# A change to a kernel

A Trainium2 kernel in raw Bass. Each change is traced through the code before it is run; then its result is given, and at the end why.

## The inputs

From the reference program:

~~~python
D_MODEL = 1024
BATCH = 1
SEQ = 256
DEPTH = 1
D_MIX = D_MODEL
D_CONV = D_MIX // 2
CONV_GROUPS = 8
D_GLA = D_MIX - D_CONV
GLA_HEADS = 4
HEAD_V = D_GLA // GLA_HEADS
HEAD_K = HEAD_V // 2
D_GLA_K = GLA_HEADS * HEAD_K
GATE_RANK = 16
GATE_NORMALIZER = 16.0
CHUNK = 64
D_FF = 2816
CONV_WIDTH = 3
EPS = 1e-6
SPLIT_SIZES = (D_CONV, D_CONV, D_CONV,
               D_GLA_K, D_GLA_K, D_GLA, D_GLA,
               GATE_RANK, GATE_RANK)
D_IN = sum(SPLIT_SIZES)
QBLK = 128
P_DIM = 256
MLA_HEADS = 8
Q_LORA = 256
KV_LORA = 128
NOPE_D = 64
ROPE_D = 32
V_D = 64
ROPE_THETA = 10000.0
ML_HEADS = 4
ML_HD = 128
ML_W = ML_HEADS * ML_HD
CONV_K = 4
MIX_W = MLA_HEADS * V_D + ML_W
IN_W = Q_LORA + KV_LORA + ROPE_D + ML_W + ML_W + ML_HEADS + ML_HEADS
N_GROUPS = 4
EXPERTS_PER_GROUP = 8
N_EXPERTS = N_GROUPS * EXPERTS_PER_GROUP
TOP_K = 2
D_EXPERT = 256
MOE_BLK = 128
_drawn_inputs = setup_inputs
def setup_inputs(seed=0):
    out = dict(first_inputs(seed))
    for name, value in second_inputs(seed + 1).items():
        if name != "x":
            out[name + "_2"] = value
    return out
def setup_inputs(seed=0):
    import zlib
    import numpy as np
    out = dict(_drawn_inputs(seed))
    spreads = {}
    factors = {'gate_bias_fwd': 2.871,
     'gate_bias_bwd': 2.804,
     'q_norm_g_2': 8.0,
     'kv_norm_g_2': 7.984,
     'conv_b_2': 3.882,
     'b_igate_2': 64.0,
     'mh_norm_g_2': 13.791,
     'ml_skip_2': 24.863,
     'b_router_group_2': 64.0,
     'b_router_expert_2': 42.057,
     'norm_ple_g_2': 64.0,
     'norm_ffn_g_2': 6.189}
    for name, (base, spread) in spreads.items():
        noise = np.random.default_rng([zlib.crc32(name.encode()), seed]).standard_normal(out[name].shape)
        drawn = base * np.exp(spread * noise) if base else spread * noise
        out[name] = jnp.asarray(drawn.astype(out[name].dtype))
    for name, factor in factors.items():
        out[name] = (out[name] * factor).astype(out[name].dtype)
    return out
~~~

## The kernel

This version passes the check below. Parts that the changes do not touch are left out, as marked.

~~~python
from contextlib import ExitStack
import numpy as np
import concourse.bass as bass
from concourse import mybir
F32 = mybir.dt.float32
F32R = mybir.dt.float32r
BF16 = mybir.dt.bfloat16
I32 = mybir.dt.int32
ALU = mybir.AluOpType
ACT = mybir.ActivationFunctionType
AX = mybir.AxisListType.X
P = 128
SEQ = 256
TB = SEQ // P
D = 1024
KD = D // P
EPS = 1e-6
# ... lines 18 to 23 left out
NT = D_FF // P
NPAIR = NT // 2
# ... lines 26 to 35 left out
COLS = 4
CAP = P // COLS
# ... lines 38 to 42 left out
UNIT = 4096
# ... lines 44 to 47 left out
ROWS = (("norm_mix_pre", 8), ("norm_ffn_pre", 8), ("conv_a", 12), ("gate_bias_fwd", 2), ("gate_bias_bwd", 2),
        ("gla_head_norm", 1), ("norm_mix_g_2", 8), ("q_norm_g_2", 2), ("kv_norm_g_2", 1), ("conv_w_2", 16),
        ("conv_b_2", 4), ("mh_norm_g_2", 4), ("ml_skip_2", 4), ("norm_ffn_g_2", 8), ("norm_ple_g_2", 8))
def build(nc, a, out):
    with ExitStack() as ctx:
        sems = {}
        STEPS = {
# ... lines 55 to 61 stand in the diff
            "act_mix1": (("lr_ready", 1), ("q_ready", 1), ("ln_ready", 1), ("k_ready", 1), ("v_ready", 2),
                         ("exp_ready", 4), ("gc_ready", 2), ("kot_ready", 2), ("gb_ready", 2),
                         ("osq_ready", 1), ("ostd_ready", 1), ("sgo_ready", 2)),
            "act_mix2": (("cstd_ready", 1), ("gln_ready", 1), ("cs_ready", 2), ("xm_ready", 2), ("sz_ready", 2),
# ... lines 66 to 83 left out
        def sig(name):
            name = shared[name][0] if name in shared else name
            if name not in sems:
                sems[name] = ctx.enter_context(nc.semaphore(name))
            return sems[name]
        def sb(name, shape, dt=F32):
            return ctx.enter_context(nc.sbuf_tensor(name, shape, dt))
        ps = ctx.enter_context(nc.psum_tensor("ps", [P, 8, 512], F32))
        x_tok = sb("x_tok", [P, TB, D])
        hh_at = -(-nc.sbuf_base // 32) * 32
        hh = sb("hh", [P, 2 * TB * D])
        hn = hh[:, 0:TB * D].rearrange("p (b d) -> p b d", b=TB)
        hT = hh[:, TB * D:2 * TB * D].rearrange("p (k t) -> p k t", k=KD)
        W_at = -(-nc.sbuf_base // 32) * 32
        W = sb("W", [P, SLOTS * UNIT])
        junk_at = -(-nc.sbuf_base // 32) * 32
        junk = sb("junk", [P, D])
        gbc = sb("gbc", [P, D])
        ident = sb("ident", [P, P])
        ones = sb("ones", [P, P])
        zb = sb("zb", [P, 512], BF16)
        mask2 = sb("mask2", [P, 2, P])
        epsc = sb("epsc", [P, 1])
        prow = sb("prow", [P, P])
        par = sb("par", [P, P])
        stat = sb("stat", [P, 64])
        small = sb("small", [P, 48])
        cw = sb("cw", [P, 132])[:]
# ... lines 112 to 130 left out
        def v3(t, a_):
            return t.rearrange("p (a b) -> p a b", a=a_)
# ... lines 133 to 176 left out
        invrow = take(32)
        wif = v3(take(64), KD)
        cwp = [take(12) for _ in range(2)]
# ... lines 180 to 188 left out
        frow3 = hn[0:44, 0, 0:3 * P].rearrange("r (t c) -> r t c", t=3)
# ... lines 190 to 192 left out
        uact = [v3(take(512), 2) for _ in range(2)]
        gact = [v3(take(512), 2) for _ in range(2)]
        cgt = [v3(take(512), 2) for _ in range(2)]
        cvt = [v3(take(512), 2) for _ in range(2)]
        KEEP = off[0]
        assert (arena_at // 4 + KEEP) % 8 == 0
        w_up_hl = [v4(t, 4, KD) for t in split_pair("w_up", arena_at, KEEP, 4096)]
# ... lines 200 to 205 stand in the diff
        sinT = take(256)
        region = take(1536)
        krw = v3(region[:, 0:256], KD)
        uqw = region[:, 256:768].rearrange("p (k h c) -> p k h c", k=2, h=A_HEADS)
# ... lines 210 to 285 left out
        def par_c(name, i, n=1):
            c = col[name] + i
            return par[:, c:c + n]
# ... lines 289 to 317 left out
        U = [W[:, s * UNIT:(s + 1) * UNIT].rearrange("p (k g n) -> p k g n", k=KD, g=2) for s in (2, 3)]
        DN = [W[:, 4 * UNIT + s * 2048:4 * UNIT + (s + 1) * 2048].rearrange("p (i n) -> p i n", i=2) for s in (0, 1)]
        KV_AT = (((5, 0), (1, 0), (5, 256)), ((0, 0), (6, 0), (0, 256)))
# ... lines 321 to 483 left out
        def _(act):
            def link(ins, count=[0]):
                count[0] += 1
                ins.then_inc(sig("act_chain"), 1)
                act.wait_ge(sig("act_chain"), count[0])
            act.dma_start(prow[0:NROW, :], a["rows"]).then_inc(sig("rows_landed"), 16)
            act.dma_start(frow3, a["conv_ffn"][0].rearrange("t (r c) -> r t c", c=P)).then_inc(sig("frow_landed"), 16)
            def norm(r, halves=range(TB)):
                for b in halves:
                    if r == 0:
                        act.wait_ge(sig("x_landed"), 32)
                    else:
                        act.wait_ge(sig("x_ready"), 2 * (r - 1) + b + 1)
                    link(act.activation(junk[:], x_tok[:, b, :], ACT.Square, scale=D ** -0.5,
                                        accum_out=stat[:, 4 * r + b:4 * r + b + 1]))
                    if r == 0 and b == 0:
# ... lines 500 to 513 stand in the diff
            for j in range(4):
                b, h = divmod(j, 2)
                act.wait_ge(sig("hT_ready"), j + 1)
                o = (slice(None), slice(4 * h, 4 * h + 4), slice(b * P, b * P + P))
                act.copy(h1[0][o], hT[o]).then_inc(sig("h1_high"), 1)
            def round_panel(n, chunks=range(4)):
# ... lines 520 to 522 left out
                for c in chunks:
                    act.copy(piece(panel_hl(n)[0], n, c), piece(panel(n), n, c)).then_inc(sig("dense_high"), 1)
            round_panel(0)
            act.wait_ge(sig("lr_done"), at("lr_done", 1))
            act.copy(lr[0:48], ps[0:48, 2, 0:SEQ]).then_inc(sig("lr_ready"), 1)
            round_panel(1)
            act.wait_ge(sig("q_done"), at("q_done", 1))
            act.mul(qT, ps[:, 3, :], 0.125).then_inc(sig("q_ready"), 1)
# ... lines 531 to 533 left out
            act.activation(t1, t1, ACT.Ln, bias=1.0).then_inc(sig("ln_ready"), 1)
            act.wait_ge(sig("k_done"), at("k_done", 1))
            act.copy(kT, ps[:, 6, :]).then_inc(sig("k_ready"), 1)
            round_panel(2)
            for b in range(TB):
                act.wait_ge(sig("v_done"), at("v_done", b + 1))
                act.copy(v_tok[:, b, :], ps[:, (7, 2)[b], :]).then_inc(sig("v_ready"), 1)
            act.wait_ge(sig("cum_ready"), at("cum_ready", 1))
            act.activation(E1, cum, ACT.Exp, scale=1.0 / 16).then_inc(sig("exp_ready"), 1)
            act.activation(E2, cum, ACT.Exp, scale=-1.0 / 16).then_inc(sig("exp_ready"), 1)
            act.activation(dec, tot, ACT.Exp, scale=1.0 / 16).then_inc(sig("exp_ready"), 1)
            act.wait_ge(sig("rest_ready"), 1)
            act.activation(tmp, tmp, ACT.Exp, scale=1.0 / 16).then_inc(sig("exp_ready"), 1)
            round_panel(3)
            for h in range(2):
                act.wait_ge(sig("gc_done"), at("gc_done", h + 1))
                act.copy(gcT[:, 2 * h:2 * h + 2, :], ps[:, 3 + h, :]).then_inc(sig("gc_ready"), 1)
            round_panel(4)
            for b in range(TB):
                act.wait_ge(sig("kot_done"), at("kot_done", b + 1))
                act.copy(kot[:, b], ps[:, b, :]).then_inc(sig("kot_ready"), 1)
            round_panel(5)
            for h in range(2):
                act.wait_ge(sig("gb_done"), at("gb_done", h + 1))
                act.copy(gbT[:, 2 * h:2 * h + 2, :], ps[:, 2 + h, :]).then_inc(sig("gb_ready"), 1)
            round_panel(6, (0, 1))
            act.wait_ge(sig("o_done"), at("o_done", 2))
            act.activation(osq, ps[:, 6:8, :], ACT.Square).then_inc(sig("osq_ready"), 1)
            act.wait_ge(sig("ya_ready"), at("ya_ready", 1))
            act.copy(y1[0][:, 0:4, :], yT[:, 0:4, :]).then_inc(sig("y1_high"), 1)
            act.wait_ge(sig("oms_ready"), at("oms_ready", 1))
            act.activation(stat[:, 28:36], stat[:, 20:28], ACT.Sqrt, scale=1.0 / P, bias=epsc[:]).then_inc(sig("ostd_ready"), 1)
            round_panel(6, (2, 3))
# ... lines 567 to 572 stand in the diff
                act.wait_ge(sig("yb_ready"), at("yb_ready", b + 1))
# ... lines 574 to 594 stand in the diff
                act.wait_ge(sig("up_used"), p * 4 + 4)
                act.wait_ge(sig("cw_ready"), p + 1)
                if not (isinstance(p, int) and p == 0):
                    act.wait_ge(sig("uact_ready"), p)
# ... lines 599 to 605 stand in the diff
                    if not (isinstance(p, int) and p == 0):
                        act.wait_ge(sig("down_used"), p * 2 + i)
                    act.copy(w_dn_hl[0][:, i], DN[q][:, i]).then_inc(sig("down_high"), 1)
                act.wait_ge(sig("tap_done"), p * 8 + 9)
                act.activation(gact[q], cgt[q], ACT.Silu).then_inc(sig("gact_ready"), 1)
                act.wait_ge(sig("uact_ready"), p + 2)
                act.copy(uact_hl[0][:, q], uact[q]).then_inc(sig("uact_high"), 1)
            act.wait_ge(sig("x_ready"), 2)
            split_up(0, 0, 0)
            conv_mlp(0, 0, 0)
            with act.Fori(0, NPAIR // 2 - 1) as i:
# ... lines 617 to 625 stand in the diff
                    c = 48 + 2 * b + (o > 0)
                    link(act.activation(junk[:, 0:n], ps[:, 2 + b, o:o + n], ACT.Square, scale=float(n) ** -0.5,
                                        accum_out=stat[:, c:c + 1]))
            act.activation(stat[:, 48:52], stat[:, 48:52], ACT.Sqrt, bias=epsc[:]).then_inc(sig("cstd_ready"), 1)
            act.wait_ge(sig("gz_ready"), at("gz_ready", 2))
            link(act.activation(gat[0:4, 2, :], gat[0:4, 1, :], ACT.Abs))
            link(act.activation(gat[0:4, 2, :], gat[0:4, 2, :], ACT.Exp, scale=-1.0))
            act.activation(gat[0:4, 2, :], gat[0:4, 2, :], ACT.Ln, bias=1.0).then_inc(sig("gln_ready"), 1)
            act.wait_ge(sig("ang_ready"), 1)
            act.activation(cosT[64:96, :], cosT[64:96, :], ACT.Sin).then_inc(sig("cs_ready"), 1)
            act.activation(sinT[64:96, :], sinT[64:96, :], ACT.Sin, scale=sgn[64:96, :]).then_inc(sig("cs_ready"), 1)
            for h in range(2):
                act.wait_ge(sig("xm_done"), at("xm_done", h + 1))
                act.copy(xmT[:, 2 * h:2 * h + 2, 3:259], v3(ps[:, 6 + h, :], 2)).then_inc(sig("xm_ready"), 1)
            for h in range(2):
                act.wait_ge(sig("z2_done"), at("z2_done", h + 1))
                act.activation(szT[:, 2 * h:2 * h + 2, :], v3(ps[:, 2 + h, :], 2), ACT.Silu).then_inc(sig("sz_ready"), 1)
            for h in range(M_HEADS):
                act.wait_ge(sig("conv2_done"), at("conv2_done", h + 1))
                act.activation(xcT[:, h, :], xcT[:, h, :], ACT.Silu, bias=par_c("conv_b_2", h)).then_inc(sig("xc_ready"), 1)
            for hp in range(4):
                act.wait_ge(sig("qa_done"), at("qa_done", hp + 1))
                act.copy(qTa[0:64, 2 * hp:2 * hp + 2, :], v3(ps[0:64, 2 * (hp % 2), :], 2)).then_inc(sig("qn_ready"), 1)
            for hp in range(4):
                act.wait_ge(sig("ka_done"), at("ka_done", hp + 1))
                act.copy(kTa[0:64, 2 * hp:2 * hp + 2, :], v3(ps[0:64, 4 + hp, :], 2)).then_inc(sig("kn_ready"), 1)
            for b in range(TB):
                act.wait_ge(sig("v2_done"), at("v2_done", b + 1))
                act.copy(v2[:, b, :], ps[:, b, :]).then_inc(sig("v2_ready"), 1)
            act.wait_ge(sig("ucol_ready"), at("ucol_ready", 1))
            act.activation(ufl, ufl, ACT.Exp, scale=-1.0).then_inc(sig("floor_ready"), 1)
# ... lines 657 to 668 left out
            for i in range(2 * 4 + 2):
                if i < 8:
# ... lines 671 to 673 left out
                    for hh in range(2):
                        act.activation(sP[i % 2][:, hh, 0:nk], sP[i % 2][:, hh, 0:nk], ACT.Exp,
                                       bias=amx[i % 2][:, hh:hh + 1], accum_out=asum[i % 2][:, hh:hh + 1])\
# ... lines 677 to 719 left out
            for b in range(TB):
                act.wait_ge(sig("rple_ready"), b + 1)
                for half in range(2):
                    act.wait_ge(sig("pg_done"), 2 * b + half + 1)
                    act.activation(sgate[:, b, 512 * half:512 * half + 512], ps[:, 4 + 2 * b + half, :],
                                   ACT.Sigmoid, scale=stat[:, 18 + b:19 + b]).then_inc(sig("sgate_ready"), 1)
                act.activation(small[:, 42:43], epsc[:], ACT.Sqrt).then_inc(sig("table_ready"), 1)
                for half in range(2):
                    act.wait_ge(sig("xo_ready"), 2 * b + half + 1)
                    o = (slice(None), b, slice(512 * half, 512 * half + 512))
                    act.activation(junk[:, 512 * half:512 * half + 512], x_tok[o], ACT.Square, scale=D ** -0.5,
                                   accum_out=small[:, 34 + 2 * b + half:35 + 2 * b + half]).then_inc(sig("xsq_ready"), 1)
                act.wait_ge(sig("ms_ready"), b + 1)
                act.activation(stat[:, 22 + b:23 + b], small[:, 38 + b:39 + b], ACT.Sqrt,
                               bias=epsc[:]).then_inc(sig("fstd_ready"), 1)
        @block.vector
        def _(dve):
            def link(ins, count=[0]):
                count[0] += 1
                ins.then_inc(sig("dve_chain"), 1)
                dve.wait_ge(sig("dve_chain"), count[0])
            dve.wait_ge(sig("par_done"), 1)
            link(dve.tensor_copy(par[:, 0:NROW], ps[:, 7, 0:NROW]))
            for t in range(3):
                dve.tensor_copy(cw.rearrange("p (r g i t) -> p t g r i", g=2, i=2, t=3)[:, t],
                                ps[:, 7, 128 + 44 * t:172 + 44 * t].rearrange("p (g r i) -> p g r i", g=2, i=2)) \
                   .then_inc(sig("params_out"), 1)
            def norm(r, gain):
                for b in range(TB):
                    std = stat[:, 4 * r + 2 + b:4 * r + 3 + b]
                    dve.wait_ge(sig("std_ready"), 2 * r + b + 1)
                    link(dve.reciprocal(std, std))
                    dve.tensor_scalar(hn[:, b, :], x_tok[:, b, :], stat[:, 4 * r + 2 + b:4 * r + 3 + b], None,
                                      ALU.mult).then_inc(sig("hn_ready"), 1)
                for j in range(4):
                    b, h = divmod(j, 2)
                    dve.wait_ge(sig("hT_done"), 4 * r + j + 1)
                    dve.tensor_tensor(hT[:, 4 * h:4 * h + 4, b * P:(b + 1) * P],
# ... lines 758 to 772 stand in the diff
                o = (slice(None), slice(4 * h, 4 * h + 4), slice(b * P, b * P + P))
                dve.wait_ge(sig("h1_high"), j + 1)
                dve.tensor_tensor(h1[1][o], hT[o], h1[0][o].bitcast(F32), ALU.subtract).then_inc(sig("h1_low"), 1)
            def remainder(n, chunks=range(4)):
                for c in chunks:
                    dve.wait_ge(sig("dense_high"), 4 * n + c + 1)
                    dve.tensor_tensor(piece(panel_hl(n)[1], n, c), piece(panel(n), n, c),
                                      piece(panel_hl(n)[0], n, c).bitcast(F32), ALU.subtract).then_inc(sig("dense_low"), 1)
            remainder(0)
            remainder(1)
            for d, name in enumerate(("gate_bias_fwd", "gate_bias_bwd")):
                dve.wait_ge(sig("pre_done"), at("pre_done", d + 1))
                dve.tensor_tensor(v3(zz[:, d, :], 2), v3(ps[:, 4 + d, :], 2),
                                  par_c(name, 0, 2).unsqueeze(2).broadcast_to([P, 2, SEQ]), ALU.add).then_inc(sig("z_ready"), 1)
            dve.wait_ge(sig("z_ready"), at("z_ready", 2))
            dve.wait_ge(sig("ln_ready"), at("ln_ready", 1))
            link(dve.scalar_tensor_tensor(la, zz, 0.0, t1, ALU.min, ALU.subtract))
# ... lines 790 to 795 left out
            dve.tensor_tensor(v3(tmp[:, 0, :], 8), totf[:, 0:8].unsqueeze(2).broadcast_to([P, 8, CH]),
                              v3(cum[:, 0, :], 8), ALU.subtract).then_inc(sig("rest_half"), 1)
            link(dve.tensor_tensor(tmp[:, 1, :], cum[:, 1, :], la[:, 1, :], ALU.subtract))
            dve.tensor_tensor(v3(cum[:, 1, :], 8), totf[:, 8:16].unsqueeze(2).broadcast_to([P, 8, CH]),
                              v3(tmp[:, 1, :], 8), ALU.subtract).then_inc(sig("cum_ready"), 1)
            dve.wait_ge(sig("rest_half"), at("rest_half", 1))
            dve.sem_inc(sig("rest_ready"), 1)
# ... lines 803 to 827 left out
            for k in range(3):
                dve.wait_ge(sig("kv_done"), at("kv_done", 3))
                for d in range(2):
                    bank, o = KV_AT[d][k]
# ... lines 832 to 859 left out
            dve.tensor_reduce(stat[:, 20:28], v3(osq.rearrange("p a t -> p (a t)"), 8), AX, ALU.add).then_inc(sig("oms_ready"), 1)
            dve.wait_ge(sig("y1_high"), 1)
            dve.tensor_tensor(y1[1][:, 0:4, :], yT[:, 0:4, :], y1[0][:, 0:4, :].bitcast(F32), ALU.subtract).then_inc(sig("y1_low"), 1)
            dve.wait_ge(sig("ostd_ready"), at("ostd_ready", 1))
            link(dve.reciprocal(stat[:, 28:36], stat[:, 28:36]))
            for b in range(TB):
                dve.tensor_tensor(on[:, b, :].rearrange("p (j h c) -> p h j c", j=2, h=2), o_ps(b),
                                  v4(stat[:, 28:36], 2, 2)[:, :, b, :].unsqueeze(3).broadcast_to([P, 2, 2, P]),
# ... lines 868 to 870 left out
            for b in range(TB):
                dve.wait_ge(sig("onT_done"), at("onT_done", b + 1))
                dve.scalar_tensor_tensor(yT[:, 4:8, b * P:(b + 1) * P], v3(ps[:, b, :], 4), par_c("gla_head_norm", 0),
                                         sgo[:, :, b * P:(b + 1) * P], ALU.mult, ALU.mult).then_inc(sig("yb_ready"), 1)
            remainder(7, (0, 1))
            for b in range(TB):
                o = (slice(None), slice(4, 8), slice(b * P, b * P + P))
# ... lines 878 to 894 stand in the diff
                    split_up(p + 1, 1 - q)
                if not (isinstance(p, int) and p == 0):
                    dve.wait_ge(sig("tap_done"), p * 8 + 1)
                dve.tensor_copy(cwp[q], cw[:, bass.ds(p * 12, 12)]).then_inc(sig("cw_ready"), 1)
                dve.wait_ge(sig("centre_done"), p * 4 + 4)
                dve.wait_ge(sig("cw_ready"), p + 1)
                for side in range(2):
# ... lines 902 to 908 stand in the diff
                                o, s = c[:, i, 0:255], u[:, 1:256]
                            dve.scalar_tensor_tensor(o, s, w, o, ALU.mult, ALU.add).then_inc(sig("tap_done"), 1)
                    dve.wait_ge(sig("tap_done"), p * 8 + 5 + 4 * side)
                for i in range(2):
                    dve.wait_ge(sig("down_high"), p * 2 + i + 1)
                    dve.tensor_tensor(w_dn_hl[1][:, i], DN[q][:, i], w_dn_hl[0][:, i].bitcast(F32),
                                      ALU.subtract).then_inc(sig("down_low"), 1)
                dve.wait_ge(sig("gact_ready"), p + 1)
                dve.tensor_tensor(uact[q], gact[q], cvt[q], ALU.mult).then_inc(sig("uact_ready"), 1)
                dve.wait_ge(sig("uact_ready"), p + 2)
                dve.wait_ge(sig("uact_high"), p + 1)
                dve.tensor_tensor(uact_hl[1][:, q], uact[q], uact_hl[0][:, q].bitcast(F32), ALU.subtract)\
                   .then_inc(sig("uact_low"), 1)
            dve.wait_ge(sig("params_out"), 3)
            dve.sem_inc(sig("tap_done"), 1)
            dve.sem_inc(sig("uact_ready"), 1)
            split_up(0, 0)
            conv_mlp(0, 0, 0)
            with dve.Fori(0, NPAIR // 2 - 1) as i:
# ... lines 928 to 936 stand in the diff
            dve.tensor_copy(icol[R0:R1], ps[R0:R1, 7, 0:1]).then_inc(sig("icol_ready"), 1)
            dve.wait_ge(sig("icol_ready"), at("icol_ready", 1))
            link(dve.tensor_copy(ang[R0:R1, :], posi[R0:R1, :].bitcast(I32)))
            link(dve.tensor_scalar(ang[R0:R1, :], ang[R0:R1, :], icol[R0:R1], None, ALU.mult))
# ... lines 941 to 945 left out
            for dst, turn in ((sinT, 0.0), (cosT, 0.25)):
                t = dst[R0:R1, :]
                link(dve.tensor_scalar(t, ang[R0:R1, :], float(1 / TWO_PI), turn, ALU.mult, ALU.add))
                link(dve.tensor_scalar(t, t, MAGIC, MAGIC, ALU.add, ALU.subtract))
# ... lines 950 to 954 left out
            dve.sem_inc(sig("ang_ready"), 1)
# ... lines 956 to 963 left out
            dve.wait_ge(sig("if_done"), at("if_done", 1))
# ... lines 965 to 1004 left out
            for hp in range(4):
                dve.wait_ge(sig("qa_done"), at("qa_done", hp + 1))
                bank = 2 * (hp % 2)
# ... lines 1008 to 1153 left out
            def dve_step(n, g, r):
# ... lines 1155 to 1159 left out
                scale = stat[:, 14:16].unsqueeze(2).broadcast_to([P, 2, COLS * CAP])
# ... lines 1161 to 1196 left out
            for b in range(TB):
                for half in range(2):
# ... lines 1199 to 1201 left out
                    dve.tensor_tensor(x_tok[o], x_tok[o], sgate[o], ALU.add).then_inc(sig("xo_ready"), 1)
# ... lines 1203 to 1208 left out
                for o in ((slice(0, D),), (slice(0, 512), slice(512, D)))[b]:
                    dve.scalar_tensor_tensor(hn[:, b, o], x_tok[:, b, o], stat[:, 22 + b:23 + b], gbc[:, o],
                                             ALU.mult, ALU.mult).then_inc(sig("out_ready"), 1)
        @block.tensor
        def _(pe):
            pe.wait_ge(sig("ident_ready"), 1)
            pe.wait_ge(sig("rows_landed"), 16)
            pe.transpose(ps[:, 7, 0:NROW], prow[0:NROW, :], ident[0:NROW, 0:NROW])
            pe.wait_ge(sig("frow_landed"), 16)
            for t in range(3):
                last = pe.transpose(ps[:, 7, 128 + 44 * t:172 + 44 * t], frow3[:, t, :], ident[0:44, 0:44])
            last.then_inc(sig("par_done"), 1)
            def norm(r):
                for j in range(4):
                    b, h = divmod(j, 2)
                    pe.wait_ge(sig("hn_ready"), 2 * r + b + 1)
                    if j >= 2:
                        pe.wait_ge(sig("hT_ready"), 4 * r + j - 1)
                    for k in range(4):
# ... lines 1228 to 1233 stand in the diff
                return pe.matmul(o, lhs[1], rhs[0], start=False, stop=last_k, skip_group_check=True)
            def project_T(n, tile, bank, signal):
                for i in range(2):
                    pe.wait_ge(sig("dense_low"), 4 * n + tile + i + 1)
                    o = slice((tile + i) * P, (tile + i + 1) * P)
                    for k in range(KD):
                        last = product(ps[:, bank, 256 * i:256 * i + 256], [t[:, k, o] for t in panel_hl(n)],
                                       [t[:, k, :] for t in h1], k == 0, k == KD - 1)
                last.then_inc(sig(signal), 1)
            norm(0)
            pe.wait_ge(sig("params_out"), 3)
            pe.wait_ge(sig("wlr_landed"), 16)
            for k in range(KD):
                last = pe.matmul(ps[0:48, 2, 0:SEQ], wlr[:, k, :], hT[:, k, :], start=(k == 0), stop=(k == KD - 1))
# ... lines 1248 to 1292 left out
            for k in range(3):
                for d in range(2):
                    c = (k, 3 - k)[d]
                    b, r = c // 2, 64 * (c % 2)
                    bank, o = KV_AT[d][k]
# ... lines 1298 to 1327 left out
            for b in range(TB):
                pe.wait_ge(sig("on_ready"), at("on_ready", b + 1))
                for h in range(HEADS):
                    last = pe.transpose(ps[:, b, h * P:(h + 1) * P], on[:, b, h * P:(h + 1) * P], ident[:])
# ... lines 1332 to 1340 left out
            for b in range(TB):
                pe.wait_ge(sig("y1_low"), b + 2)
                for half in range(2):
                    for k in range(4, KD):
                        pe.wait_ge(sig("dense_low"), 4 * (6 + half) + k // 2 + 1)
# ... lines 1346 to 1352 stand in the diff
            def up(p, q):
                if not (isinstance(p, int) and p == 0):
# ... lines 1355 to 1362 stand in the diff
                pe.wait_ge(sig("uact_low"), p + 1)
                for i in range(2):
                    pe.wait_ge(sig("down_low"), p * 2 + i + 1)
                    for b in range(TB):
                        for half in range(2):
                            last = product(ps[:, 4 + 2 * b + half, :], [t[:, q, i, b * P:(b + 1) * P] for t in uact_hl],
# ... lines 1369 to 1401 stand in the diff
                                     start=(k == 0), stop=(k == KD - 1))
            last.then_inc(sig("if_done"), 1)
            pe.wait_ge(sig("krw_ready"), 2)
            for n in range(2):
                for k in range(KD):
                    w = wA[:, k, C2_KR:C2_KR + ROPE] if n == 0 else krw[:, k, :]
                    last = pe.matmul(ps[64:96, 4, 256 * n:256 * n + 256], w, hT[:, k, :], start=(k == 0), stop=(k == KD - 1))
            last.then_inc(sig("kr_done"), 1)
            pe.wait_ge(sig("kr_done"), at("kr_done", 1))
            pe.sem_inc(sig("a2_used"), 1)
# ... lines 1412 to 1420 left out
            tiles(PAN[0], (6, 7), hT, "xm_done")
            pe.wait_ge(sig("xm_done"), at("xm_done", 2))
            pe.sem_inc(sig("xm_used"), 1)
            pe.wait_ge(sig("cn_ready"), at("cn_ready", 4))
            for b in range(TB):
                for k in range(3):
                    last = pe.transpose(ps[:, b, k * P:(k + 1) * P], cn[:, b, k * P:(k + 1) * P], ident[:])
                last.then_inc(sig("cT_done"), 1)
# ... lines 1429 to 1431 left out
            pe.sem_inc(sig("zw_used"), 1)
# ... lines 1433 to 1435 left out
            for hp in range(4):
                bank = 2 * (hp % 2)
# ... lines 1438 to 1724 left out
~~~

## The check

Each version is built for the chip and then run in the instruction-level simulator with its race detector on. The run must end, and the outputs must be finite and agree with the reference within bounds. A version can fail by a data race, a semaphore race, a deadlock, NaN or inf, wrong values, a read of memory that it has not written, or a refusal by the build. The simulator fills memory that was never written with NaN and refuses most reads of bytes that still belong to an earlier tile.

## Change 1, to the kernel above

~~~diff
--- before.py
+++ after.py
@@ -55,7 +55,7 @@
             "pe_mix1": (("lr_done", 1), ("q_done", 1), ("pre_done", 2), ("k_done", 1), ("v_done", 2), ("gc_done", 2),
                         ("scores_done", 4), ("kot_done", 2), ("gv_done", 2), ("kv_done", 3), ("gb_done", 2),
                         ("o_done", 2), ("go_done", 2), ("onT_done", 2)),
-            "pe_mix2": (("icol_done", 1), ("c_done", 2), ("if_done", 1), ("kr_done", 1), ("xm_done", 2), ("cT_done", 2),
+            "pe_mix2": (("c_done", 2), ("icol_done", 1), ("if_done", 1), ("kr_done", 1), ("xm_done", 2), ("cT_done", 2),
                         ("z2_done", 2), ("qa_done", 4), ("ka_done", 4), ("v2_done", 2), ("gT_done", 1), ("negM_done", 2),
                         ("mq_done", 2), ("mk_done", 2), ("mv_done", 2)),
             "pe_route": (("hmT_done", 2), ("y2_done", 2), ("logits_done", 1), ("pT_done", 1), ("rank_done", 1)),
@@ -200,6 +200,7 @@
         uact_hl = [v4(t, 2, 2) for t in split_pair("uact", arena_at, KEEP + 8192, 1024)]
         hT_hl = [v3(t, KD) for t in split_pair("hT", W_at, 0, 2048)]
         w_dn_hl = [v3(t, 2) for t in split_pair("w_down", W_at, UNIT, 2048)]
+        last_dn = [[t[:, 2 * i].rearrange("p k n -> p (k n)") for i in range(2)] for t in w_up_hl]
         assert KEEP + 8192 + 2048 <= NAR
         off[0] = KEEP
         cosT = take(256)
@@ -500,14 +501,34 @@
                         act.wait_ge(sig("cleared"), 8)
                     act.activation(stat[:, 4 * r + 2 + b:4 * r + 3 + b], stat[:, 4 * r + b:4 * r + b + 1], ACT.Sqrt,
                                    bias=epsc[:]).then_inc(sig("std_ready"), 1)
-            def post_norm(r):
-                for b in range(TB):
-                    act.wait_ge(sig("y_done"), 2 * r + b + 1)
-                    c = 40 + 4 * r + b
-                    link(act.activation(junk[:], ps[:, 4 + 2 * b:6 + 2 * b, :], ACT.Square, scale=D ** -0.5,
-                                        accum_out=stat[:, c:c + 1]))
-                    act.activation(stat[:, c + 2:c + 3], stat[:, c:c + 1], ACT.Sqrt,
-                                   bias=epsc[:]).then_inc(sig("ystd_ready"), 1)
+            def hand_over(r, b):
+                n = 2 * r + b
+                for h in range(2):
+                    if h == 0:
+                        act.wait_ge(sig("y_done"), n + 1)
+                    else:
+                        act.wait_ge(sig("yg_ready"), 2 * n + 1)
+                    act.activation(junk[:, 512 * h:512 * h + 512], ps[:, 4 + 2 * b + h, :], ACT.Square, scale=D ** -0.5,
+                                   accum_out=stat[:, 60 + h:61 + h]).then_inc(sig("ysq_ready"), 1)
+                act.wait_ge(sig("yms_ready"), n + 1)
+                act.activation(stat[:, 42 + 4 * r + b:43 + 4 * r + b], stat[:, 40 + 4 * r + b:41 + 4 * r + b], ACT.Sqrt)\
+                   .then_inc(sig("ystd_ready"), 1)
+                if b == 1 and r == 0:
+                    round_h(0)
+                c = 4 * (r + 1) + b
+                for h in range(2):
+                    act.wait_ge(sig("xh_ready"), 2 * n + h + 1)
+                    act.activation(junk[:, 512 * h:512 * h + 512], x_tok[:, b, 512 * h:512 * h + 512], ACT.Square, scale=D ** -0.5,
+                                   accum_out=stat[:, 62 + h:63 + h]).then_inc(sig("xhsq_ready"), 1)
+                act.wait_ge(sig("xms_ready"), n + 1)
+                act.activation(stat[:, c + 2:c + 3], stat[:, c:c + 1], ACT.Sqrt).then_inc(sig("std_ready"), 1)
+                act.wait_ge(sig("rstd_ready"), n + 1)
+                act.mul(hn[:, b, 512:D], x_tok[:, b, 512:D], stat[:, c + 2:c + 3]).then_inc(sig("hn_half"), 1)
+            def round_h(j):
+                b, h = divmod(j, 2)
+                act.wait_ge(sig("hT_ready"), 4 + j + 1)
+                o = (slice(None), slice(4 * h, 4 * h + 4), slice(b * P, b * P + P))
+                act.copy(hT_hl[0][o], hT[o]).then_inc(sig("hT_high"), 1)
             act.wait_ge(sig("cleared"), 8)
             act.activation(small[:, 47:48], epsc[:], ACT.Sqrt).then_inc(sig("table_ready"), 1)
             norm(0)
@@ -567,6 +588,7 @@
             for h in range(2):
                 act.wait_ge(sig("go_done"), at("go_done", h + 1))
                 act.activation(sgo[:, 2 * h:2 * h + 2, :], ps[:, 4 + h, :], ACT.Silu).then_inc(sig("sgo_ready"), 1)
+            act.activation(small[:, 45:46], epsc[:], ACT.Sqrt).then_inc(sig("table_ready"), 1)
             act.dma_start(gbc[:], a["norm_mix_post"][0:1, :].broadcast_to([P, D])).then_inc(sig("gbc_landed"), 16)
             round_panel(7, (0, 1))
             for b in range(TB):
@@ -574,21 +596,18 @@
                 o = (slice(None), slice(4, 8), slice(b * P, b * P + P))
                 act.copy(y1[0][o], yT[o]).then_inc(sig("y1_high"), 1)
             round_panel(7, (2, 3))
-            post_norm(0)
-            act.wait_ge(sig("x_ready"), 2)
+            for b in range(TB):
+                hand_over(0, b)
             act.dma_start(gbc[:], a["norm_ffn_post"][0:1, :].broadcast_to([P, D])).then_inc(sig("gbc_landed"), 16)
-            norm(1)
-            for j in range(4):
-                b, h = divmod(j, 2)
-                act.wait_ge(sig("hT_ready"), 4 + j + 1)
-                o = (slice(None), slice(4 * h, 4 * h + 4), slice(b * P, b * P + P))
-                act.copy(hT_hl[0][o], hT[o]).then_inc(sig("hT_high"), 1)
+            for j in range(1, 4):
+                round_h(j)
             def split_up(p, q, h):
                 act.wait_ge(sig(f"up_landed{q}"), h * 32 + 32)
                 for c in range(4):
+                    i, g = divmod(c, 2)
                     if not (isinstance(p, int) and p == 0):
                         act.wait_ge(sig("up_used"), p * 4 + c - 3)
-                    act.copy(w_up_hl[0][:, c], U[q][:, :, c // 2, (c % 2) * P:(c % 2 + 1) * P]).then_inc(sig("up_high"), 1)
+                    act.copy(w_up_hl[0][:, c], U[q][:, :, g, i * P:(i + 1) * P]).then_inc(sig("up_high"), 1)
             def conv_mlp(p, q, h, more=True):
                 if more:
                     split_up(p + 1, 1 - q, h + q)
@@ -599,7 +618,7 @@
                 for g, c in ((0, cgt[q]), (1, cvt[q])):
                     for i in range(2):
                         w = cwp[q][:, 6 * g + 3 * i + 1:6 * g + 3 * i + 2]
-                        act.activation(c[:, i, :], ps[:, 2 * q + g, 256 * i:256 * i + 256], ACT.Copy,
+                        act.activation(c[:, i, :], ps[:, 2 * q + i, 256 * g:256 * g + 256], ACT.Copy,
                                        scale=w).then_inc(sig("centre_done"), 1)
                 act.wait_ge(sig(f"down_landed{q}"), h * 16 + 16)
                 for i in range(2):
@@ -617,9 +636,24 @@
                 conv_mlp(i * 2 + 1, 1, i)
                 conv_mlp(i * 2 + 2, 0, i + 1)
             conv_mlp(NPAIR - 2, 1, NPAIR // 2 - 1)
-            conv_mlp(NPAIR - 1, 0, NPAIR // 2, more=False)
-            post_norm(1)
-            norm(2)
+            p = NPAIR - 1
+            act.wait_ge(sig("cw_ready"), p + 1)
+            act.wait_ge(sig("uact_ready"), p)
+            act.wait_ge(sig("down_landed0"), (NPAIR // 2) * 16 + 16)
+            for i in range(2):
+                act.wait_ge(sig("up_used"), p * 4 + 2 * i + 1)
+                act.copy(last_dn[0][i], DN[0][:, i]).then_inc(sig("down_high"), 1)
+                act.wait_ge(sig("up_used"), p * 4 + 2 * i + 2)
+                for g, c in ((0, cgt[0]), (1, cvt[0])):
+                    w = cwp[0][:, 6 * g + 3 * i + 1:6 * g + 3 * i + 2]
+                    act.activation(c[:, i, :], ps[:, i, 256 * g:256 * g + 256], ACT.Copy, scale=w).then_inc(sig("centre_done"), 1)
+                act.wait_ge(sig("tap_done"), p * 8 + 5 + 4 * i)
+                act.activation(gact[0][:, i], cgt[0][:, i], ACT.Silu).then_inc(sig("gact_ready"), 1)
+                act.wait_ge(sig("uact_ready"), p + 2 + i)
+                act.copy(uact_hl[0][:, 0, i], uact[0][:, i]).then_inc(sig("uact_high"), 1)
+            act.activation(small[:, 46:47], epsc[:], ACT.Sqrt).then_inc(sig("table_ready"), 1)
+            for b in range(TB):
+                hand_over(1, b)
             act.wait_ge(sig("c_done"), at("c_done", 2))
             for b in range(TB):
                 for n, o in ((QL, 0), (KVL, QL)):
@@ -758,15 +792,55 @@
                                       ps[:, h, :].rearrange("p (k t) -> p k t", k=4),
                                       par_c(gain, 4 * h, 4).unsqueeze(2).broadcast_to([P, 4, P]),
                                       ALU.mult).then_inc(sig("hT_ready"), 1)
-            def post_norm(r):
+            def turn_out(r, gain, j):
+                b, h = divmod(j, 2)
+                bank = (j, j + 2 * b)[r == 2]
+                dve.wait_ge(sig("hT_done"), 4 * r + j + 1)
+                dve.tensor_tensor(hT[:, 4 * h:4 * h + 4, b * P:(b + 1) * P], v3(ps[:, bank, :], 4),
+                                  par_c(gain, 4 * h, 4).unsqueeze(2).broadcast_to([P, 4, P]), ALU.mult).then_inc(sig("hT_ready"), 1)
+            def hand_over(r, gain):
                 dve.wait_ge(sig("gbc_landed"), 16 * (r + 1))
                 for b in range(TB):
-                    c = 42 + 4 * r + b
-                    dve.wait_ge(sig("ystd_ready"), 2 * r + b + 1)
-                    link(dve.reciprocal(stat[:, c:c + 1], stat[:, c:c + 1]))
-                    link(dve.scalar_tensor_tensor(hn[:, b, :], ps[:, 4 + 2 * b:6 + 2 * b, :].rearrange("p a b -> p (a b)"),
-                                                  stat[:, c:c + 1], gbc[:], ALU.mult, ALU.mult))
-                    dve.tensor_tensor(x_tok[:, b, :], x_tok[:, b, :], hn[:, b, :], ALU.add).then_inc(sig("x_ready"), 1)
+                    n = 2 * r + b
+                    dve.wait_ge(sig("y_done"), n + 1)
+                    for h in (1, 0):
+                        if h == 0:
+                            dve.wait_ge(sig("ysq_ready"), 2 * n + 1)
+                        dve.tensor_tensor(hn[:, b, 512 * h:512 * h + 512], ps[:, 4 + 2 * b + h, :], gbc[:, 512 * h:512 * h + 512],
+                                          ALU.mult).then_inc(sig("yg_ready"), 1)
+                    dve.wait_ge(sig("ysq_ready"), 2 * n + 2)
+                    dve.scalar_tensor_tensor(stat[:, 40 + 4 * r + b:41 + 4 * r + b], stat[:, 60:61], EPS, stat[:, 61:62], ALU.add,
+                                             ALU.add).then_inc(sig("yms_ready"), 1)
+                    if b == 1:
+                        turn_out(r + 1, gain, 0)
+                        turn_out(r + 1, gain, 1)
+                    ry = stat[:, 42 + 4 * r + b:43 + 4 * r + b]
+                    dve.wait_ge(sig("ystd_ready"), n + 1)
+                    link(dve.reciprocal(ry, ry))
+                    dve.wait_ge(sig("yg_ready"), 2 * n + 2)
+                    for h in range(2):
+                        o = (slice(None), b, slice(512 * h, 512 * h + 512))
+                        dve.scalar_tensor_tensor(x_tok[o], hn[o], ry, x_tok[o], ALU.mult, ALU.add).then_inc(sig("xh_ready"), 1)
+                    dve.wait_ge(sig("xh_ready"), 2 * n + 2)
+                    dve.sem_inc(sig("x_ready"), 1)
+                    c = 4 * (r + 1) + b
+                    dve.wait_ge(sig("xhsq_ready"), 2 * n + 2)
+                    dve.scalar_tensor_tensor(stat[:, c:c + 1], stat[:, 62:63], EPS, stat[:, 63:64], ALU.add,
+                                             ALU.add).then_inc(sig("xms_ready"), 1)
+                    if b == 1 and r == 0:
+                        lower_h(0)
+                    dve.wait_ge(sig("std_ready"), 2 * (r + 1) + b + 1)
+                    dve.reciprocal(stat[:, c + 2:c + 3], stat[:, c + 2:c + 3]).then_inc(sig("rstd_ready"), 1)
+                    dve.wait_ge(sig("rstd_ready"), n + 1)
+                    dve.tensor_scalar(hn[:, b, 0:512], x_tok[:, b, 0:512], stat[:, c + 2:c + 3], None,
+                                      ALU.mult).then_inc(sig("hn_ready"), 1)
+                turn_out(r + 1, gain, 2)
+                turn_out(r + 1, gain, 3)
+            def lower_h(j):
+                b, h = divmod(j, 2)
+                o = (slice(None), slice(4 * h, 4 * h + 4), slice(b * P, b * P + P))
+                dve.wait_ge(sig("hT_high"), j + 1)
+                dve.tensor_tensor(hT_hl[1][o], hT[o], hT_hl[0][o].bitcast(F32), ALU.subtract).then_inc(sig("hT_low"), 1)
             norm(0, "norm_mix_pre")
             for j in range(4):
                 b, h = divmod(j, 2)
@@ -878,17 +952,14 @@
                 dve.wait_ge(sig("y1_high"), b + 2)
                 dve.tensor_tensor(y1[1][o], yT[o], y1[0][o].bitcast(F32), ALU.subtract).then_inc(sig("y1_low"), 1)
             remainder(7, (2, 3))
-            post_norm(0)
-            norm(1, "norm_ffn_pre")
-            for j in range(4):
-                b, h = divmod(j, 2)
-                o = (slice(None), slice(4 * h, 4 * h + 4), slice(b * P, b * P + P))
-                dve.wait_ge(sig("hT_high"), j + 1)
-                dve.tensor_tensor(hT_hl[1][o], hT[o], hT_hl[0][o].bitcast(F32), ALU.subtract).then_inc(sig("hT_low"), 1)
+            hand_over(0, "norm_ffn_pre")
+            for j in range(1, 4):
+                lower_h(j)
             def split_up(p, q):
                 for c in range(4):
+                    i, g = divmod(c, 2)
                     dve.wait_ge(sig("up_high"), p * 4 + c + 1)
-                    dve.tensor_tensor(w_up_hl[1][:, c], U[q][:, :, c // 2, (c % 2) * P:(c % 2 + 1) * P],
+                    dve.tensor_tensor(w_up_hl[1][:, c], U[q][:, :, g, i * P:(i + 1) * P],
                                       w_up_hl[0][:, c].bitcast(F32), ALU.subtract).then_inc(sig("up_low"), 1)
             def conv_mlp(p, q, h, more=True):
                 if more:
@@ -902,7 +973,7 @@
                     for g, c in ((0, cgt[q]), (1, cvt[q])):
                         for i in range(2):
                             w = cwp[q][:, 6 * g + 3 * i + 2 * side:6 * g + 3 * i + 2 * side + 1]
-                            u = ps[:, 2 * q + g, 256 * i:256 * i + 256]
+                            u = ps[:, 2 * q + i, 256 * g:256 * g + 256]
                             if side == 0:
                                 o, s = c[:, i, 1:256], u[:, 0:255]
                             else:
@@ -928,9 +999,31 @@
                 conv_mlp(i * 2 + 1, 1, i)
                 conv_mlp(i * 2 + 2, 0, i + 1)
             conv_mlp(NPAIR - 2, 1, NPAIR // 2 - 1)
-            conv_mlp(NPAIR - 1, 0, NPAIR // 2, more=False)
-            post_norm(1)
-            norm(2, "norm_mix_g_2")
+            p = NPAIR - 1
+            dve.wait_ge(sig("tap_done"), p * 8 + 1)
+            dve.tensor_copy(cwp[0], cw[:, p * 12:p * 12 + 12]).then_inc(sig("cw_ready"), 1)
+            dve.wait_ge(sig("cw_ready"), p + 1)
+            for i in range(2):
+                dve.wait_ge(sig("down_high"), p * 2 + i + 1)
+                dve.tensor_tensor(last_dn[1][i], DN[0][:, i], last_dn[0][i].bitcast(F32), ALU.subtract).then_inc(sig("down_low"), 1)
+                dve.wait_ge(sig("centre_done"), p * 4 + 2 * i + 2)
+                for side in range(2):
+                    for g, c in ((0, cgt[0]), (1, cvt[0])):
+                        w = cwp[0][:, 6 * g + 3 * i + 2 * side:6 * g + 3 * i + 2 * side + 1]
+                        u = ps[:, i, 256 * g:256 * g + 256]
+                        if side == 0:
+                            o, s = c[:, i, 1:256], u[:, 0:255]
+                        else:
+                            o, s = c[:, i, 0:255], u[:, 1:256]
+                        dve.scalar_tensor_tensor(o, s, w, o, ALU.mult, ALU.add).then_inc(sig("tap_done"), 1)
+                    dve.wait_ge(sig("tap_done"), p * 8 + 1 + 4 * i + 2 * side + 2)
+                dve.wait_ge(sig("gact_ready"), p + 1 + i)
+                dve.tensor_tensor(uact[0][:, i], gact[0][:, i], cvt[0][:, i], ALU.mult).then_inc(sig("uact_ready"), 1)
+                dve.wait_ge(sig("uact_ready"), p + 2 + i)
+                dve.wait_ge(sig("uact_high"), p + 1 + i)
+                dve.tensor_tensor(uact_hl[1][:, 0, i], uact[0][:, i], uact_hl[0][:, 0, i].bitcast(F32), ALU.subtract)\
+                   .then_inc(sig("uact_low"), 1)
+            hand_over(1, "norm_mix_g_2")
             R0, R1 = 64, 96
             dve.wait_ge(sig("small_landed"), 16 * 9)
             dve.wait_ge(sig("icol_done"), at("icol_done", 1))
@@ -1228,6 +1321,17 @@
                         last = pe.transpose(ps[:, h, k * P:(k + 1) * P], hn[:, b, (4 * h + k) * P:(4 * h + k + 1) * P], ident[:])
                     last.then_inc(sig("hT_done"), 1)
                 pe.wait_ge(sig("hT_ready"), 4 * r + 4)
+            def turn_h(r, b):
+                for h in range(2):
+                    j = 2 * b + h
+                    bank = (j, j + 2 * b)[r == 2]
+                    if h == 0:
+                        pe.wait_ge(sig("hn_ready"), 2 * r + b + 1)
+                    else:
+                        pe.wait_ge(sig("hn_half"), 2 * (r - 1) + b + 1)
+                    for k in range(4):
+                        last = pe.transpose(ps[:, bank, k * P:(k + 1) * P], hn[:, b, (4 * h + k) * P:(4 * h + k + 1) * P], ident[:])
+                    last.then_inc(sig("hT_done"), 1)
             def product(o, lhs, rhs, first, last_k):
                 pe.matmul(o, lhs[0], rhs[0], start=first, stop=False, skip_group_check=True)
                 pe.matmul(o, lhs[0], rhs[1], start=False, stop=False, skip_group_check=True)
@@ -1346,7 +1450,8 @@
                         last = product(ps[:, 4 + 2 * b + half, :], [t[:, k, b * P:(b + 1) * P] for t in y1],
                                        [t[:, k, :] for t in panel_hl(6 + half)], False, k == KD - 1)
                 last.then_inc(sig("y_done"), 1)
-            norm(1)
+            for b in range(TB):
+                turn_h(1, b)
             pe.wait_ge(sig("x_ready"), 2)
             for n in range(4):
                 pe.matmul(ps[:, 4 + n, :], zb[:, 0:P], zb[:], start=True, stop=False, skip_group_check=True)
@@ -1355,8 +1460,11 @@
                     pe.wait_ge(sig("tap_done"), p * 8 - 7)
                 for c in range(4):
                     pe.wait_ge(sig("up_low"), p * 4 + c + 1)
-                    o = ps[:, 2 * q + c // 2, 256 * (c % 2):256 * (c % 2) + 256]
+                    i, g = divmod(c, 2)
+                    o = ps[:, 2 * q + i, 256 * g:256 * g + 256]
                     for k in range(KD):
+                        if isinstance(p, int) and p == 0 and c == 0 and k % 4 == 0:
+                            pe.wait_ge(sig("hT_low"), 3 + k // 4)
                         last = product(o, [t[:, c, k, :] for t in w_up_hl], [t[:, k, :] for t in hT_hl], k == 0, k == KD - 1)
                     last.then_inc(sig("up_used"), 1)
             def down(p, q):
@@ -1369,33 +1477,33 @@
                                            [t[:, i, 512 * half:512 * half + 512] for t in w_dn_hl], False, True)
                     last.then_inc(sig("down_used"), 1)
             pe.sem_inc(sig("down_used"), 1)
-            pe.wait_ge(sig("hT_low"), 4)
             up(0, 0)
             with pe.Fori(0, NPAIR // 2) as i:
                 up(i * 2 + 1, 1)
                 down(i * 2, 0)
                 up(i * 2 + 2, 0)
                 down(i * 2 + 1, 1)
-            pe.wait_ge(sig("uact_low"), NPAIR)
-            pe.wait_ge(sig("down_low"), 2 * NPAIR)
             for b in range(TB):
                 for i in range(2):
+                    pe.wait_ge(sig("uact_low"), NPAIR + i)
+                    pe.wait_ge(sig("down_low"), 2 * (NPAIR - 1) + i + 1)
                     for half in range(2):
                         last = product(ps[:, 4 + 2 * b + half, :], [t[:, 0, i, b * P:(b + 1) * P] for t in uact_hl],
-                                       [t[:, i, 512 * half:512 * half + 512] for t in w_dn_hl], False, True)
+                                       [t[i][:, 512 * half:512 * half + 512] for t in last_dn], False, True)
                 last.then_inc(sig("y_done"), 1)
             pe.wait_ge(sig("y_done"), 4)
             pe.sem_inc(sig("mlp_done"), 2)
-            norm(2)
-            pe.wait_ge(sig("small_landed"), 16 * 9)
-            pe.wait_ge(sig("const2"), 5)
-            pe.matmul(ps[64:96, 7, 0:1], invrow[0:1, :], ones[0:1, 0:1], start=True, stop=True).then_inc(sig("icol_done"), 1)
             pe.wait_ge(sig("a2_landed"), 16)
             for b in range(TB):
+                turn_h(2, b)
+                pe.wait_ge(sig("hT_ready"), 4 * 2 + 2 * b + 2)
                 for k in range(KD):
                     last = pe.matmul(ps[:, 2 + b, 0:QL + KVL], hT[:, k, b * P:(b + 1) * P], wA[:, k, 0:QL + KVL],
                                      start=(k == 0), stop=(k == KD - 1))
                 last.then_inc(sig("c_done"), 1)
+            pe.wait_ge(sig("small_landed"), 16 * 9)
+            pe.wait_ge(sig("const2"), 5)
+            pe.matmul(ps[64:96, 7, 0:1], invrow[0:1, :], ones[0:1, 0:1], start=True, stop=True).then_inc(sig("icol_done"), 1)
             for n in range(2):
                 for k in range(KD):
                     last = pe.matmul(ps[0:4, 5, 256 * n:256 * n + 256], wif[:, k, 4 * n:4 * n + 4], hT[:, k, :],
~~~

### Trace

1. Hunks in order.
- `pe_mix2`: `c_done` moves ahead of `icol_done` in the shared semaphore.
- `last_dn`: views of `w_up_hl` chunks 0 and 2.
- ACT: `hand_over` and `round_h` replace `post_norm`/`norm` (`junk` halves, stat 60..63, new semaphores such as `ysq_ready`, `xh_ready`, `hn_half`). Sqrt preloads into `small` 45 and 46. `split_up` is reordered, centre banks become `2*q+i`, and the last pair is written out.
- DVE: `turn_out`, `hand_over`, `lower_h`, matching tap banks, last pair by halves.
- PE: `turn_h`, `hT_low` waits inside `up`, last down from `last_dn`, `c` projection interleaved with `turn_h(2, b)`, `icol` after it.

2. Shared order. PE now issues `c_done`, `c_done`, `icol_done`, then `if_done`. The list gives c 1 and 2, icol 3. ACT waits `at("c_done", 2)`=2 and DVE waits icol at 3. One engine makes all the increments, in list order. Closed.

3. Layer handover, bank use. With n=0, ACT squares bank 4 while DVE multiplies bank 5 (`for h in (1, 0)`). ACT goes to bank 5 only after `yg_ready` 1, and DVE to bank 4 only after `ysq_ready` 1. PE meanwhile writes banks 6 and 7 for b=1. The Trainium skill's PSUM page makes two engines on one bank × quadrant an error, reads included; these crossed waits keep them apart. For n=3 the counts are 7 and 7, the same form.

4. Statistics. ACT writes stat 60 and 61. DVE waits `ysq_ready` 2n+2, forms s0+EPS+s1, and increments `yms_ready`. ACT waits n+1 before its Sqrt and before reusing 60/61, so the overwrite is ordered. The scale `D ** -0.5` makes the halves sum to the mean square, and EPS replaces the bias. Columns 62/63 follow the same pattern through `xms_ready`. The columns lie inside the 64 of `stat`; no printed line uses them otherwise.

5. Same-engine dependences on DVE. `hn` halves are read after `yg_ready` 2n+2; `ry` is linked; `x_tok` after `xh_ready` 2n+2; the reciprocal after its own `rstd_ready`. The VectorE page says the drain does not protect such reads, so each needs a wait, and each has one. `x_ready` by `sem_inc` follows a wait on the completion of both halves, so it is not an early sequencer increment.

6. Two writers of `hn`. DVE writes columns 0:512 and ACT 512:D, ACT after `rstd_ready`, which follows the DVE reads of both halves. PE waits `hn_ready` for h=0 and `hn_half` for h=1: r=1, b=0 gives 3 and 1; r=2, b=1 gives 6 and 4. Producers reach exactly these. `act.mul` takes a `[P,1]` AP; ScalarE accepts a per-partition pointer scale, which `ACT.Copy, scale=w` uses too. Closed apart from the wrapper's own code.

7. Could the b=1 interleave cycle? DVE does `turn_out(1, ·, 0)` and 1 before it waits `ystd_ready` 2; they need PE's `turn_h(1, 0)`, which needs only b=0 results. ACT's `round_h(0)` needs `hT_ready` 5, already given by DVE. DVE's `lower_h(0)` needs `hT_high` 1, issued by ACT before the x squares. For r=1, PE holds at `hT_ready` 10, which DVE gives after `y_done` 4, incremented before `turn_h(2, 0)`. No cycle.

8. Is a transpose bank overwritten too soon, now that `norm(1)`'s final wait is gone? Banks 0..3 hold j=0..3. `up(0,0)` writes bank 0 after `hT_low` 3, and bank 1 later; each `hT_low` follows `hT_ready`, so turn-outs 0..2 are read. k=4 waits `hT_low` 4, which covers j=3 before `up(1,1)` reaches banks 2 and 3. For operands, k 0..3 needs j=0,2 and k 4..7 needs j=1,3; 3 then 4 suffices. `hT_hl` shares W slot 0 with earlier panels, but `round_h(0)` follows PE's transpose, after all y products in PE order, and the TensorE page states that matmuls complete in program order.

9. For r=2, j=2,3 give banks 4,5. These held y for b=0; PE reaches them after `hn_ready` 6, later than both engines' reads. The c results go to 2 and 3, whose pair-9 taps finished. `icol` in bank 7 follows the b=1 y reads. `hT` columns for b=0 are read before DVE writes b=1 columns, and the two are disjoint.

10. Ordinary pairs. Chunk c holds (i, g); ACT and DVE slice `g, i*P`; PE writes bank `2*q+i`, column 256g; centre and taps read the same. Two chunks in one bank run one after the other, so the second `start` clears bits and leaves the finished data.

11. Last pair, p=10 of 11. `last_dn[0][0]` is written at `up_used` 41, after chunk 0 was consumed; `[1]` at 43, after chunk 2. Chunk sizes are 8×128=1024, matching a DN row. DVE's low halves follow `down_high` 21 and 22. Centres i=0 start at 42 on bank 0 while PE fills bank 1, so no collision.

12. Last-pair counts. `centre_done` targets 42, 44; taps start at 81 and ACT waits 85, 89, while DVE waits 83, 85, 87, 89. `gact_ready` 11, 12; `uact_ready` starts at 11, so waits of 12, 13 fit; `uact_high` and `uact_low` 11, 12. ACT's i=1 work follows `uact_high` i=0, which DVE awaits: no cycle.

13. Does dropping ACT's `down_used` wait expose `uact_hl[:, 0]`? Its last reader is `down(8, 0)`. Pair 9's i=1 wait was `down_used` 19 = 1+18, so that down is complete. DVE writes its half after `uact_high`. `w_dn_hl` may still be read by `down(9,1)`, but the last pair no longer writes it. This is why `last_dn` exists.

14. Lifetime of `last_dn`. It starts at `KEEP`, shared with `cosT`, `sinT` and `region`, among others. DVE writes of the tables follow `hand_over(1)`, after `y_done`. The waits before the writes into `region` are left out; PE raises `mlp_done` only after `y_done` 4, but which writes wait on it is not printed.

15. `gbc` reload: ACT passes `rstd_ready` 2 first, later than all DVE reads of `gbc`. Eight new semaphore names appear; the total cannot be formed.

16. No printed line shows a fault. The riskiest new access is the `last_dn` write over live up-weights, closed by `up_used` `p*4 + 2*i + 1`. What remains open is the unseen gating of the `region` writes. The forecast is a pass.

Verdict before the run: it passes the check (chance of passing: 77 in 100).

### Result

The version passed the check. It also gave the right result on a Trainium2 chip.

## Why change 1 passed

A near version failed with a data race:

~~~text
PsumBankConflict: PSUM bank conflict (core 0): DVE READ(ps) and the earlier PE WRITE(ps) both use PSUM bank 7, partitions 64-95, and nothing orders them: the earlier instruction is PE instruction #2109 and engine DVE is only synchronized with PE instructions through #2108.
Prior Instruction I-4313 :  PE Matmult wait:S[x_ready]>=4 out=[dt.float32@ps_set+265728:[[4096, 32], [1, 1]]] in=[dt.float32@ones_set:[[128, 1], [1, 1]], dt.float32@arena_set+712:[[19072, 1], [1, 32]]] start_tensor_calc=True stop_tensor_calc=True tile_size=(32, 32) tile_position=(0, 64)  update:S[pe_mix2]++1
[cut]
~~~

From that version to this one:

~~~diff
--- before.py
+++ after.py
@@ -56,5 +56,5 @@
                         ("scores_done", 4), ("kot_done", 2), ("gv_done", 2), ("kv_done", 3), ("gb_done", 2),
                         ("o_done", 2), ("go_done", 2), ("onT_done", 2)),
-            "pe_mix2": (("icol_done", 1), ("c_done", 2), ("if_done", 1), ("kr_done", 1), ("xm_done", 2), ("cT_done", 2),
+            "pe_mix2": (("c_done", 2), ("icol_done", 1), ("if_done", 1), ("kr_done", 1), ("xm_done", 2), ("cT_done", 2),
                         ("z2_done", 2), ("qa_done", 4), ("ka_done", 4), ("v2_done", 2), ("gT_done", 1), ("negM_done", 2),
                         ("mq_done", 2), ("mk_done", 2), ("mv_done", 2)),
@@ -1497,9 +1497,4 @@
             for b in range(TB):
                 turn_h(2, b)
-                if b == 1:
-                    pe.wait_ge(sig("small_landed"), 16 * 9)
-                    pe.wait_ge(sig("const2"), 5)
-                    pe.wait_ge(sig("x_ready"), 4)
-                    pe.matmul(ps[64:96, 7, 0:1], invrow[0:1, :], ones[0:1, 0:1], start=True, stop=True).then_inc(sig("icol_done"), 1)
                 pe.wait_ge(sig("hT_ready"), 4 * 2 + 2 * b + 2)
                 for k in range(KD):
@@ -1507,4 +1502,7 @@
                                      start=(k == 0), stop=(k == KD - 1))
                 last.then_inc(sig("c_done"), 1)
+            pe.wait_ge(sig("small_landed"), 16 * 9)
+            pe.wait_ge(sig("const2"), 5)
+            pe.matmul(ps[64:96, 7, 0:1], invrow[0:1, :], ones[0:1, 0:1], start=True, stop=True).then_inc(sig("icol_done"), 1)
             for n in range(2):
                 for k in range(KD):
~~~

Rule, from the code: `pe_mix2` is one counting semaphore, so each `at(...)` target is right only if PE increments in the order the list declares. The riskiest place is the move of `icol_done`.

This version declares `("c_done", 2), ("icol_done", 1)`, and PE runs both `c` projections before the `invrow` matmul. ACT waits for 2 and DVE for 3, so DVE's copy of `ps[R0:R1, 7, 0:1]` cannot start before that matmul has completed.

The near version kept `icol_done` first in the list but issued the matmul inside the loop at `b == 1`, after the first `c_done`. DVE's target was therefore 1, already met by the `c_done` of `b = 0`. The message fits this. The unordered write is PE #2109, the `ps[64:96, 7, 0:1]` matmul that updates `pe_mix2`. DVE is known to be past #2108 only, likely the last transpose of `turn_h(2, 1)`, seen through `hT_done`. The message is cut before the reader; the `icol` copy is the likely one. The Trainium skill's PSUM page makes TensorE writing and VectorE reading one bank and quadrant at once an error.

Against earlier readers of bank 7 the matmul is covered by PE's wait for `hT_ready` 12, given after the last `y` reads.

The trace in hindsight. The forecast was right. Step 2 decided it: "One engine makes all the increments, in list order", with `c_done` at 1 and 2 and `icol_done` at 3; the near version breaks exactly that agreement. Step 9 covers the other side of the same matmul, the earlier `y` reads of bank 7. Recounted: `up_used` 41 and 43, `centre_done` 42 and 44, `tap_done` 83 to 89, `down_used` 19, eight new semaphore names. Step 14 rested on left-out lines for the writes into `region`; the semaphore total in step 15 was not formed. The build and both runs settle those two doubts for this version.

To carry over. When an instruction that increments a shared counting semaphore is moved, list the increments in the new issue order and compare them with the declared order from which the wait targets are computed.
